# A change to a kernel

A Trainium2 kernel in raw Bass. Each change is traced through the code before it is run; then its result is given, and at the end why.

## The inputs

From the reference program:

~~~python
D_MODEL = 1024
BATCH = 1
SEQ = 512
DEPTH = 2
CHUNK = 64
N_META = 16
N_A = DEPTH // 2
N_B = DEPTH - N_A
D_FF = 2816
POOL_WINDOWS = (2, 4, 8, 16)
N_POOL_GROUPS = len(POOL_WINDOWS)
POOL_GROUP = D_MODEL // N_POOL_GROUPS
N_HEADS = 8
QK_NOPE = 64
QK_ROPE = 32
V_HEAD = 64
KV_RANK = 256
Q_RANK = 384
ROPE_THETA = 10000.0
Q_BLOCK = 128
EPS = 1e-6
DEPTH_2 = 1
HEAD_DIM = 64
W_ATTN = N_HEADS * HEAD_DIM
C_CONF = D_MODEL // 2
CONF_WIDTH = 31
C_SC = D_MODEL // 2
SC_WIDTH = 3
N_BRANCH = 3
D_FF_2 = ((8 * D_MODEL + 2) // 3 + 255) // 256 * 256
BLOCK_Q = 128
SPLIT_SIZES = (W_ATTN, W_ATTN, W_ATTN, C_CONF, C_CONF, C_SC, C_SC, C_SC, N_BRANCH * D_MODEL)
SPLIT_IDX = tuple(int(i) for i in np.cumsum(SPLIT_SIZES)[:-1])
N_IN = int(sum(SPLIT_SIZES))
_drawn_inputs = setup_inputs
def setup_inputs(seed=0):
    out = dict(first_inputs(seed))
    for name, value in second_inputs(seed + 1).items():
        if name != "x":
            out[name + "_2"] = value
    return out
def setup_inputs(seed=0):
    import zlib
    import numpy as np
    out = dict(_drawn_inputs(seed))
    spreads = {}
    factors = {'kv_in_norm': 3.573,
     'kv_latent_norm': 3.584,
     'q_latent_norm': 4.994,
     'q_norm_g_2': 7.58,
     'k_norm_g_2': 7.648,
     'conf_dw_b_2': 5.107,
     'conf_ln_g_2': 3.375,
     'conf_ln_b_2': 8.0,
     'gate_b_2': 8.0}
    for name, (base, spread) in spreads.items():
        noise = np.random.default_rng([zlib.crc32(name.encode()), seed]).standard_normal(out[name].shape)
        drawn = base * np.exp(spread * noise) if base else spread * noise
        out[name] = __import__('jax').numpy.asarray(drawn.astype(out[name].dtype))
    for name, factor in factors.items():
        out[name] = (out[name] * factor).astype(out[name].dtype)
    return out
~~~

## The kernel

This version passes the check below. Parts that the changes do not touch are left out, as marked.

~~~python
from contextlib import ExitStack
import numpy as np
import concourse.bass as bass
from concourse import mybir
F32 = mybir.dt.float32
F32R = mybir.dt.float32r
ALU = mybir.AluOpType
ACT = mybir.ActivationFunctionType
AX_X = mybir.AxisListType.X
P = 128
D = 1024
KD = D // P
SEQ = 512
NT = SEQ // P
NMETA = 16
T1 = SEQ + NMETA
HALF = T1 // 2
FF = 2816
PAIRS = (2, 3, 3, 3)
FMAX = 2 * max(PAIRS)
KP = KD // 2
NH, DN, DR, DV = 8, 64, 32, 64
DQK = DN + DR
HROWS = 6 * NH
RKV, RQ = 256, 384
KKV, KQ = RKV // P, RQ // P
# ... lines 27 to 31 left out
CT = CW // P
CONV, SCW = 31, 3
BRANCHES = (0, 2, 1)
RING = 5
RAW = 6
UW = 1024
# ... lines 38 to 43 stand in the diff
C_MAIN = 6 * P
BAND = 2 * P
ZSTEP = P - POOL_W[-1]
TAB_Q, TAB_KEY = range(2)
GAIN = {}
for _n, _k in (("ffn1_norm", 16), ("mix_norm", 16), ("ffn2_norm", 16), ("pool_scale", 8),
# ... lines 50 to 57 left out
        self.value, self.slot, self.known = {}, {}, False
# ... lines 59 to 67 left out
    def at(self, eng, name):
        return self.value[eng, name] if self.known else 1
# ... lines 70 to 84 left out
def units():
# ... lines 86 to 90 left out
    def ffn(f):
        for part, pairs in enumerate(PAIRS):
            st = f"gu{f}{part}"
            for it in range(pairs):
                base, order = len(out), turns(part, it)
# ... lines 96 to 123 left out
U0 = {}
# ... lines 125 to 140 left out
for _u, _unit in enumerate(UNITS):
    if _unit.raw is None:
        for _what, _i in _unit.add:
            if _what == "raw":
                USERS[_i].append(_u)
    else:
        USERS[_unit.raw].append(_u)
    ADDS.append((ADDS[-1] if ADDS else 0) + (_unit.raw is not None and _u not in BY_DVE))
    SLOT_ADDS.append((SLOT_ADDS[_u - RING] if _u >= RING else 0) + (_unit.raw is not None and _u not in BY_DVE))
def landed(r):
    return 16 * (r // RAW + 1)
def down_steps(n, dg, part):
# ... lines 153 to 170 stand in the diff
    after = {"z": 3, "r": 1, "o": 1}
    order = [quarters.pop(0)]
    for hd in range(NH):
        for what, n in after.items():
            order.append((what, hd))
            order += quarters[:n]
            del quarters[:n]
    return order + quarters
def program(nc, w, out, C):
    C.start()
    at = C.at
    ctx = ExitStack()
    with ctx:
        def sem(name):
            return ctx.enter_context(nc.semaphore(name))
        top = [nc.sbuf_base if not callable(nc.sbuf_base) else nc.sbuf_base()]
        limit = nc.sbuf_usable_end if not callable(nc.sbuf_usable_end) else nc.sbuf_usable_end()
        def place(name, shape, dt=F32, at=None):
            size = int(np.prod(shape[1:])) * 4
            size = (size + 31) // 32 * 32
            if at is None:
                at = top[0]
                top[0] += size
                assert top[0] <= limit, (name, top[0], limit)
            return nc.alloc_sbuf_tensor_at(name, list(shape), dt, offset=at)
# ... lines 196 to 200 left out
        top[0] = (top[0] + 31) // 32 * 32
        raw = place("raw", [P, RAW, UW])
        wH = place("wH", [P, RING, UW], F32R)
        wS_at = top[0]
        wL = place("wL", [P, RING, UW], F32R)
# ... lines 206 to 215 left out
        ss = place("ss", [P, T1])
# ... lines 217 to 219 left out
        t2 = place("t2", [P, 2, T1])
        m = place("m", [P, 2, T1])
        sq = place("sq", [P, 2, T1])
        small = place("small", [P, 16 + 3 * NH])
        zx = zone(3 * CT * SEQ * 8 + KD * SEQ * 8)
        zs = zone(KD * SEQ * 4)
# ... lines 226 to 245 left out
        xL = place("xL", [P, KD, SEQ], F32R, zx + 3 * CT * SEQ * 8 + KD * SEQ * 4)
        za = zx
        clat = place("clat", [P, KKV, T1], F32, zs)
        krope = place("krope", [P, T1], F32, zs + KKV * T1 * 4)
        tab = place("tab", [P, 2, T1], F32, zs + 3 * T1 * 4)
        kept_at = zs + (KD * SEQ - 6 * HALF) * 4
# ... lines 252 to 265 stand in the diff
        assert zb >= zv + (NT + 1) * NH * DV * 4 + 2 * SEQ * 4
        kcat = place("kcat", [P, NH, T1], F32, zb)
        pT = place("pT", [P, 2, NT, SEQ], F32, zb + NH * T1 * 4)
        prob = place("prob", [P, 4, T1], F32, z1 + 4 * T1 * 4)
        hbw = CONV - 1 + SEQ
        scw = SCW - 1 + SEQ
        zk = za + 2 * CT * SEQ * 4
        zc = zk + 2 * CT * SEQ * 4
        hb = place("hb", [P, CT, hbw], F32, za + (2 * CT * SEQ - CT * hbw) * 4)
# ... lines 275 to 322 left out
        ps = ctx.enter_context(nc.psum_tensor("ps", [P, 2 * SLOTS, BANK], F32))
# ... lines 324 to 329 left out
        def pairs(ap):
            return ap.rearrange("p (c n) -> p c n", c=2)
        def slot(name, T):
            s = C.slot.get(name, 0)
            return ps[:, 2 * s:2 * s + 2, 0:HALF] if T == T1 else ps[:, 2 * s, 0:T]
        def like(ap, T):
# ... lines 336 to 341 stand in the diff
            return ap.bitcast(F32)
        def gcol(name, k):
            if name == "block2":
                return gblk[:, k:k + 1]
            if name.endswith("norm1"):
                name, k = name[:-1], k + KD
# ... lines 348 to 353 left out
        dve_done = sem("dve_done")
        act_done = sem("act_done")
# ... lines 356 to 374 left out
        def _(sp):
            def load_x(k):
                sp.dma_start(h[:, k:k + 2, :], w["tokens"][:, k:k + 2, :]).then_inc(s_x[k // 2], 16)
            def load(src):
                r = next_load[0]
                next_load[0] += 1
                if r >= RAW:
                    for u in USERS[r - RAW]:
                        if UNITS[u].raw is None:
                            sp.wait_ge(dve_done, at("dve", f"sum:{u}"))
                        else:
                            sp.wait_ge(h_done, u + 1)
                            if u in BY_DVE:
                                sp.wait_ge(dve_done, at("dve", f"low:{u}"))
# ... lines 389 to 391 left out
                sp.dma_start(raw[:, r % RAW, 0:n].rearrange("p (a b) -> p a b", a=src.shape[1]),
                             src).then_inc(raw_in[r % RAW], 16)
# ... lines 394 to 424 left out
            sp.wait_ge(dve_done, at("dve", f"up:gu1{len(PAIRS) - 1}:{PAIRS[-1] - 1}"))
# ... lines 426 to 436 left out
            sp.wait_ge(dve_done, at("dve", f"up:gu3{len(PAIRS) - 1}:{PAIRS[-1] - 1}"))
# ... lines 438 to 461 left out
            for k in range(KD):
                sp.wait_ge(dve_done, at("dve", f"h:f4out:{k}"))
# ... lines 464 to 479 left out
        def _(pe):
            owner = [None] * SLOTS
            count = [0]
            def done(ins, name):
                ins.then_inc(pe_done, 1)
                C.tick("pe", name)
# ... lines 486 to 491 left out
            def group(name, reader=None, s=None):
                if s is None:
                    s = ahead(0)
                    count[0] += 1
                free(s)
                owner[s] = reader or ("dve", "rd:" + name)
                C.slot[name] = s
                return s
            def product(s, T, wcol, sl, rhs, start, stop):
                aH_, aL_ = rhs
                parts = [(0, HALF), (HALF, T1)] if T == T1 else [(0, T)]
                wh, wl = wH[:, sl, wcol:wcol + P], wL[:, sl, wcol:wcol + P]
                for n, (lhs, r) in enumerate(((wh, aH_), (wh, aL_), (wl, aH_))):
                    for c, (a, b) in enumerate(parts):
                        ins = nc.tensor.matmul(ps[:, 2 * s + c, 0:b - a], lhs, r[:, a:b],
                                               start=start and n == 0, stop=stop and n == 2,
                                               skip_group_check=True)
                return ins
            def weights(u):
                if UNITS[u].raw is None or u in BY_DVE:
                    pe.wait_ge(dve_done, at("dve", f"low:{u}"))
                else:
                    pe.wait_ge(h_done, u + 1)
                    pe.wait_ge(lo_in[u % RING], 16 * SLOT_ADDS[u])
# ... lines 516 to 574 left out
            def ffn(f):
# ... lines 576 to 580 left out
                for part, n in enumerate(PAIRS):
                    st = f"gu{f}{part}"
                    for it in range(n):
# ... lines 584 to 589 left out
                        for i, p in enumerate(turns(part, it)):
# ... lines 591 to 603 left out
                            elif p == 7:
                                s = x
                                pe.wait_ge(act_done, at("act", f"{st}:{it}:c6"))
                            else:
                                s = x
                            for j in range(2):
                                if p == 4:
                                    pe.wait_ge(dve_done, at("dve", f"{st}:{it}:u22{j}"))
                                for k in range(KP):
                                    if part == 0 and it == 1 and j == 0 and p in (4, 5, 6, 7):
                                        pe.wait_ge(dve_done, at("dve", f"x{p}:f{f}:{k}"))
# ... lines 615 to 617 left out
                                    for q, (lhs, rhs) in enumerate(((wh, xh), (wh, xl), (wl, xh))):
                                        ins = nc.tensor.matmul(ps[:, 2 * s + j, 0:TH], lhs, rhs,
                                                               start=p in (1, 5, 2) and k == q == 0,
                                                               stop=p in (2, 3, 4) and k == KP - 1 and q == 2,
                                                               skip_group_check=True)
# ... lines 623 to 627 left out
                    order = (3 - x, 1, 2, x)
                    for dg in range(2):
                        sl = []
                        for js in down_steps(n, dg, part):
                            for j in js:
                                weights(u + dg * n + j)
                            for d in range(4):
                                if js[0] == 0:
                                    sl.append(group(f"{st}:{4 * dg + d}", None, order[d]))
                                for fl in range(2 * js[0], 2 * js[-1] + 2):
                                    j, e = fl // 2, fl % 2
                                    if dg == 0 and d == 0 and e == 0:
                                        pe.wait_ge(dve_done, at("dve", f"gu{f}{part}:{j}:lo"))
# ... lines 641 to 648 left out
            def transposed(dst, src, n):
                return nc.tensor.transpose(dst, src, ident[0:n, 0:n])
# ... lines 651 to 654 left out
            def maps(t, gs):
                if t not in sl:
                    sl[t] = group(f"zt:{t}", ("act", f"zt:{t}"))
                for g in gs:
                    for a in range(2):
                        k = 2 * g + a
                        if t == 0:
                            pe.wait_ge(dve_done, at("dve", f"xl:pool:{k}"))
                        c = (g % 2 * 2 + a) * 2 * P
                        wh, wl = (x[:, (U0["pool"] + g // 2) % RING, c:c + 2 * P] for x in (wH, wL))
                        xh, xl = (x[:, k, ztok[t]] for x in (xH0, xL0))
                        for n, (lhs, r) in enumerate(((xh, wh), (xh, wl), (xl, wh))):
                            ins = nc.tensor.matmul(ps[:, 2 * sl[t] + g // 2, g % 2 * 2 * P:(g % 2 + 1) * 2 * P],
                                                   lhs, r, start=a == 0 and n == 0, stop=a == 1 and n == 2,
                                                   skip_group_check=True)
                if g == len(POOL_W) - 1:
                    done(ins, f"zt:{t}")
            last = len(POOL_W) - 1
# ... lines 673 to 676 left out
            pe.wait_ge(dve_done, at("dve", f"ss:pool:{KD - 1}"))
# ... lines 678 to 686 left out
            for d in range(KD):
                s = group(f"pool:{d}")
                band = bands[:, d // 2, :]
                for t, (o, end) in enumerate(zout):
                    if d == 0:
                        pe.wait_ge(act_done, at("act", f"zt:{t}"))
                    b0 = (P if t else 0) + o - ztok[t].start
# ... lines 694 to 701 left out
            for j in range(4):
                weights(U0["dkv"] + j)
                for d in range(3):
                    for a in range(2):
                        k = 2 * j + a
                        if d == 0:
                            pe.wait_ge(dve_done, at("dve", f"xl:dkv:{k}"))
# ... lines 709 to 716 left out
            for j in range(3):
                s = group(f"dq:{j}")
                weights(U0["dq"] + j)
                for k in range(KD):
                    if j == 0:
                        pe.wait_ge(dve_done, at("dve", f"xl:dq:{k}"))
# ... lines 723 to 727 left out
            for d in range(4):
                s = group(f"uk:{d}", ("act", f"kplain{2 * d + 1}"))
                for k in range(KKV):
                    if d == 0:
                        pe.wait_ge(dve_done, at("dve", f"cnl:{k}"))
# ... lines 733 to 736 left out
            weights(U0["uv"])
            for t in range(NT + 1):
                s = group(f"uv:{t}")
                a = NMETA + t * P if t < NT else 0
                sl_ = U0["uv"] % RING
                for k in range(KKV):
                    wh, wl = (x[:, sl_, k * 512:(k + 1) * 512] for x in (wH, wL))
                    ch, cl = (x[:, k, a:a + P] for x in (cnH, cnL))
                    for n, (lhs, r) in enumerate(((ch, wh), (ch, wl), (cl, wh))):
# ... lines 746 to 801 stand in the diff
                    group(f"{stage}:{2 * n + f}")
                if f == 0:
                    weights(u + e)
                s = C.slot[f"{stage}:{2 * n + f}"]
                for k in ks:
                    if kwait and f == 0:
                        pe.wait_ge(dve_done, at("dve", f"xl:{kwait}:{4 * e + k}"))
                    ins = product(s, SEQ, k * 2 * P + f * P, (u + e) % RING, xs(4 * e + k),
# ... lines 810 to 816 left out
            def mpair(u, stage, n, kwait=None):
                for e in range(2):
                    for ks in ((range(3), [3]) if kwait and e else (range(4),)):
                        for f in range(2):
                            quarter(u, stage, n, e, f, kwait, ks)
            def head_stats(n):
                for f in range(2 * n, 2 * n + 2):
                    pe.wait_ge(dve_done, at("dve", f"sql:qk:{f}"))
                    for e, part in enumerate((sqH, sqL)):
                        ins = nc.tensor.matmul(ps[0:2 * NH, 1, :], maskR[:, 0, f * 2 * NH:(f + 1) * 2 * NH],
                                               part[:, f % 2, :], start=f == e == 0, stop=f == NH - 1 and e == 1,
                                               skip_group_check=True)
                    done(ins, f"st:qk:{f}")
            def head_scales(a, b):
                for f in range(a, b):
                    pe.wait_ge(dve_done, at("dve", "hr" if f < 3 else f"qkn{f - 3}"))
                    done(nc.tensor.matmul(ps[:, f % 3 * 2 + 3, :], headsR[0:HROWS, f * P:(f + 1) * P],
                                          hscale[0:HROWS, :], start=True, stop=True), f"hr:{f}")
            for n in range(4):
# ... lines 836 to 842 left out
                if n == 2:
                    s = group("rcol")
                    for t in range(NT):
                        ins = nc.tensor.matmul(ps[:, 2 * s, t:t + 1], rs[0:1, t * P:(t + 1) * P],
                                               ones[0:1, 0:1], start=t == 0, stop=t == NT - 1,
                                               skip_group_check=True)
                    done(ins, "rcol")
            sl = [group(f"v:{t}") for t in range(NT)]
            for j in range(4):
                weights(U0["v"] + j)
                for t in range(NT):
                    for a in range(2):
                        k = 2 * j + a
                        wh, wl = (x[:, (U0["v"] + j) % RING, a * 512:(a + 1) * 512] for x in (wH, wL))
# ... lines 857 to 866 left out
                if j == 1:
                    pe.wait_ge(act_done, at("act", "heads"))
                if j:
                    head_scales(3 * j - 3, min(3 * j, NH))
            def logits(hd):
                pe.wait_ge(act_done, at("act", f"qpad{hd}"))
                if hd == 0:
                    pe.wait_ge(dve_done, at("dve", f"qkn{NH - 1}"))
                if hd:
                    pe.wait_ge(dve_done, at("dve", f"rd:o2:{hd - 1}"))
                for j in reversed(range(NT)):
# ... lines 878 to 881 left out
                    done(nc.tensor.matmul(b[:, 0:P], maskR[:, 0, :], maskR[:, 1, :], start=False, stop=False,
                                          skip_group_check=True), f"z{hd}:{j}")
            def sums(hd):
                for j in reversed(range(NT)):
                    b = ps[:, 2 * j + 1, :]
                    pe.wait_ge(dve_done, at("dve", f"sp{hd}:{j}"))
                    ins = nc.tensor.matmul(b[:, 0:SEQ - j * P], ntri, spl(j), start=False, stop=j == NT - 1,
                                           skip_group_check=True)
                    if later(j):
                        pe.wait_ge(dve_done, at("dve", f"later{hd}:{j}"))
# ... lines 892 to 895 left out
            def values(hd):
                b = ps[:, 2 * NT - 1, :]
                for j in reversed(range(NT)):
                    pe.wait_ge(act_done, at("act", f"a{hd}:{j}"))
# ... lines 900 to 914 left out
            for turn, b in enumerate(BRANCHES):
                for p in range(4):
# ... lines 917 to 919 left out
                    for e in range(2):
                        s = group(f"y{b}:{2 * p + e}")
                        for k in range(CT):
                            if p == 0 and e == 0:
                                pe.wait_ge(dve_done, at("dve", f"{ready[b]}{k}"))
# ... lines 925 to 934 left out
            for p in range(4):
                u = U0["wo2"] + 2 * p
                sl = [group(f"wo2:{2 * p}"), group(f"wo2:{2 * p + 1}")]
                for e in range(2):
                    weights(u + e)
                    for f in range(2):
                        for k in range(4):
                            if p == 0 and f == 0:
                                pe.wait_ge(dve_done, at("dve", f"mgl{4 * e + k}"))
# ... lines 944 to 951 left out
        def _(act):
            def fn(ins, *names):
                ins.then_inc(act_done, 1)
                C.tick("act", *names)
            def on_dve(name):
                act.wait_ge(dve_done, at("dve", name))
            def on_pe(name):
                act.wait_ge(pe_done, at("pe", name))
# ... lines 960 to 976 left out
            def after(stage, j, name):
                high(U0[stage] + j + RING, name)
# ... lines 979 to 1107 left out
            def ffn(f, own_gain, p=None, gain=None):
                T = ftok(f)
                kept_back = None
                for part, n in enumerate(PAIRS):
# ... lines 1112 to 1121 left out
                    for dg in range(2):
                        steps = down_steps(n, dg, part)
# ... lines 1124 to 1178 left out
            for k in range(KKV):
                on_dve("ss:dkv:7")
                act.wait_ge(act_done, at("act", f"clat{k}"))
# ... lines 1182 to 1196 left out
            for hd in range(NH):
                on_pe(f"uk:{hd // 2}")
                r = hd % 2 * DN
                fn(nc.scalar.activation(pairs(kcat[0:DN, hd, :]), slot(f"uk:{hd // 2}", T1)[r:r + DN],
                                        ACT.Copy), f"kplain{hd}")
            after("uk", 0, "uk:3")
            on_dve("var:cq")
            fn(nc.scalar.activation(sd[:, 0:SEQ], var[:, 0:SEQ], ACT.Abs_reciprocal_sqrt), "sd:cq")
# ... lines 1205 to 1234 stand in the diff
                    on_dve(f"h:f3:{d}")
                    plain_block(3, d, ("ffn2_norm1",))
                    square(3, d)
            for k in range(KP):
                scaled_block(3, k, ("ffn2_norm1",))
            ffn(3, ("ffn2_norm1",), "final")
            for n in range(4):
                after("qk", 2 * n, f"qk:u{U0['qk'] + 2 * n}")
                after("qk", 2 * n + 1, f"qk:{2 * n + 1}")
# ... lines 1244 to 1264 left out
            def query(hd):
                on_dve(f"qz{hd}")
                if hd == 0:
                    fn(nc.scalar.activation(maskR[:, 0, :], ident, ACT.Copy))
                    fn(nc.scalar.activation(maskR[:, 1, :], mask, ACT.Copy))
                r = slice(hd % 2 * DV, hd % 2 * DV + DV)
                fn(nc.scalar.activation(qpad[r, :], q2[r, hd // 2, :], ACT.Copy), f"qpad{hd}")
            def softplus(hd):
# ... lines 1273 to 1275 left out
                for j in reversed(range(NT)):
                    act.wait_ge(act_done, at("act", f"abs{hd}:{j}"))
                    fn(nc.scalar.activation(spl(j), spl(j), ACT.Exp, scale=-1.0), f"exp{hd}:{j}")
                for j in reversed(range(NT)):
                    act.wait_ge(act_done, at("act", f"exp{hd}:{j}"))
                    fn(nc.scalar.activation(spl(j), spl(j), ACT.Ln, bias=ones[:, 0:1]), f"ln{hd}:{j}")
            query(0)
            behind = None
            for what, *at_ in blend_order() + [("end",)]:
# ... lines 1285 to 1298 left out
                if behind is not None:
# ... lines 1300 to 1302 left out
                    behind = None
                if what in ("cf", "sc"):
# ... lines 1305 to 1307 left out
                    if what == "cf" and n % 2 and e == f == 1:
                        behind = 2 * n
            def layer_norm(p):
# ... lines 1311 to 1319 left out
                elif p == 3:
                    for c in range(CT):
                        on_dve(f"ln:{c}")
                        fn(nc.scalar.activation(hbn[:, c % 2, 0:SEQ], lnt[:, c % 2, 0:SEQ], ACT.Silu,
                                                bias=gcol("conf_ln_b_2", c), scale=gcol("conf_ln_g_2", c)),
                           f"hbn{c}")
                        act.wait_ge(act_done, at("act", f"hbn{c}"))
                        fn(nc.scalar.activation(hbH[:, c, :], hbn[:, c % 2, 0:SEQ], ACT.Copy), f"hbh{c}")
            for turn, b in enumerate(BRANCHES):
                for p in range(4):
# ... lines 1330 to 1332 left out
                    for e in range(2):
                        d = 2 * p + e
                        on_dve(f"rd:gate{b}:{d}")
                        fn(nc.scalar.activation(t2[:, e, 0:SEQ], t1[:, e, 0:SEQ], ACT.Sigmoid,
                                                bias=gcol("gate_b_2", b * KD + d)), f"sig{b}:{d}")
# ... lines 1338 to 1359 left out
        def _(dve):
            V = nc.vector
            def do(ins, *names):
                ins.then_inc(dve_done, 1)
                C.tick("dve", *names)
            def own(name=None):
                dve.wait_ge(dve_done, at("dve", name) if name else C.here("dve"))
            def on_act(name):
                dve.wait_ge(act_done, at("act", name))
            def on_pe(name):
                dve.wait_ge(pe_done, at("pe", name))
# ... lines 1371 to 1407 left out
            def after(stage, j, name):
                sums(U0[stage] + j + RING, name)
                lows(U0[stage] + j + RING)
# ... lines 1411 to 1632 left out
            def ffn(f, own_gain, p=None, gain=None):
                T = ftok(f)
                for part, n in enumerate(PAIRS):
# ... lines 1636 to 1643 left out
                    last = part == len(PAIRS) - 1
                    st = f"dn{f}{part}"
                    for d in range(KD):
                        name = f"{st}:{d}"
                        dg = d // 4
                        steps = down_steps(n, dg, part)
# ... lines 1650 to 1675 left out
            cols = {n: gains[:, GAIN[n][0]:GAIN[n][0] + KD] for n in ("final_norm", "mix_norm_g_2")}
# ... lines 1677 to 1740 left out
            for k in range(KKV):
                on_act(f"cnh:{k}")
                do(V.tensor_tensor(cnL[:, k, :], clat[:, k, :], f32(cnH[:, k, :]), ALU.subtract), f"cnl:{k}")
            for k in range(KQ):
                if k == 2:
                    scales("dq", SEQ)
                    add_square("cq", 0, SEQ)
                    add_square("cq", 1, SEQ)
                on_act(f"cqh:{k}")
                do(V.scalar_tensor_tensor(cqL[:, k, 0:SEQ], slot(f"dq:{k}", SEQ), gcol("q_latent_norm", k),
# ... lines 1751 to 1807 stand in the diff
                do(V.tensor_tensor(x2[:, d, :], slot(f"wo:{d}", SEQ), x2[:, d, :], ALU.add),
                   f"rd:wo:{d}", f"h:f3:{d}")
                if d % 2:
                    after("wo", d // 2, f"wo:{d}")
                if d:
                    plain_block(3, d - 1, ("ffn2_norm1",))
# ... lines 1814 to 1904 left out
            def sc(n):
# ... lines 1906 to 1928 left out
                        own()
                elif part == 2:
                    for e in range(2):
                        do(V.tensor_tensor(hcr[:, 2 * p + e, :], t1[:, e, 0:SEQ], m[:, e, 0:SEQ], ALU.mult),
                           f"hcr{2 * p + e}")
            ahead = {"z": 2, "r": 4, "o": 4}
# ... lines 1935 to 1940 stand in the diff
                    hd, = at_
                    for j in reversed(range(NT)):
                        on_act(f"ln{hd}:{j}")
                        do(V.scalar_tensor_tensor(spl(j), ps[:, 2 * j + 1, 0:SEQ - j * P], 0.0, spl(j),
                                                  ALU.max, ALU.add), f"sp{hd}:{j}")
                        if j == NT - 1:
                            C.also("dve", f"later{hd}:{j - 1}")
                        elif j:
# ... lines 1949 to 1964 left out
                if behind:
# ... lines 1966 to 1968 left out
                    behind = None
# ... lines 1970 to 1973 left out
                if what in ("cf", "sc"):
                    n, e, f = at_
                    taps(ahead[since])
                    if e == f == 1:
                        behind = (what, n)
# ... lines 1979 to 2083 left out
    for n, (_, k) in GAIN.items():
# ... lines 2085 to 2104 left out
    C = Counts()
    build(C)
    C.known = True
# ... lines 2108 to 2110 left out
~~~

## The check

Each version is built for the chip and then run in the instruction-level simulator with its race detector on. The run must end, and the outputs must be finite and agree with the reference within bounds. A version can fail by a data race, a semaphore race, a deadlock, NaN or inf, wrong values, a read of memory that it has not written, or a refusal by the build. The simulator fills memory that was never written with NaN and refuses most reads of bytes that still belong to an earlier tile. The race detector takes semaphore waits and drains, with what follows from them, as order. Queue order serves between TensorE's matmuls and transposes, except in the row-tile case below; on another engine it does not order a compute instruction's write after an earlier compute instruction's read, whatever the distance. It also counts as data races, when nothing orders them, two engines on one PSUM bank and 32-partition quadrant, reads included; two matmuls from different row tiles of one tiling mode into one bank and quadrant; and two Pool instructions in which different Q7 cores both read or both write the same 16 partitions, the cores being counted from each operand's start partition. A wait on an engine's compute instruction covers its earlier compute instructions. Most reads of SBUF or PSUM bytes last written under another tensor's name are refused, padding included.

## Change 1, to the kernel above

~~~diff
--- before.py
+++ after.py
@@ -38,6 +38,7 @@
 SLOTS = 4
 BANK = 512
 NEG = -1.0e30
+MROW, KMETA = 2 * NMETA, 6 * NMETA
 TURN = (3, 1, 2, 0)
 POOL_W = (2, 4, 8, 16)
 C_ID, C_NTRI, C_NONE, C_ONE, C_HEAD, C_MASK = (i * P for i in range(6))
@@ -153,18 +154,24 @@
     if dg and part == len(PAIRS) - 1:
         return [(j,) for j in range(n - 2)] + [(n - 2, n - 1)]
     return [(j,) for j in range(n)]
+LAG = 3
+META_BANKS, MLA_BANKS = (0, 1), (2, 3, 4, 5, 6, 7)
+WO_AHEAD = 3
 def mla_order():
     steps = [(h, i) for h in range(NH) for i in range(NT)]
-    order = []
-    for s in range(len(steps) + 3):
-        if s < len(steps):
-            order.append(("S",) + steps[s])
-        if s >= 3:
-            hd, i = steps[s - 3]
-            if i == 2 and hd:
-                order.append(("V", hd - 1, 0))
-            order.append(("T",) + steps[s - 3])
-    return order + [("V", NH - 1, 0)]
+    queries = {(0, 0): 1, (0, 1): 2, (0, 2): 3, (1, 1): 4, (2, 1): 5, (3, 1): 6, (4, 1): 7}
+    order = [("Q", 0, 0)]
+    for n, (hd, i) in enumerate(steps):
+        order.append(("S", hd, i))
+        if n >= LAG:
+            order.append(("T",) + steps[n - LAG])
+        if i == 1 and hd >= 2:
+            order.append(("V", hd - 2, 0))
+        if (hd, i) in queries:
+            order.append(("Q", queries[hd, i], 0))
+    last = NH - 1
+    return order + [("T", last, 1), ("V", last - 1, 0), ("T", last, 2), ("T", last, 3), ("W", 0, 0), ("W", 1, 0),
+                    ("V", last, 0), ("W", 2, 0)]
 def blend_order():
     quarters = [(st, n, e, f) for st, pairs in (("cf", 4), ("sc", 6)) for n in range(pairs)
                 for e in range(2) for f in range(2)]
@@ -252,14 +259,14 @@
         kept = place("kept", [P, 3, 2, HALF], F32, kept_at)
         cqH = place("cqH", [P, KQ, SEQ], F32R, za)
         cqL = place("cqL", [P, KQ, SEQ], F32R, za + KQ * SEQ * 4)
-        oH = place("oH", [P, NH // 2, SEQ], F32R, za)
-        oL = place("oL", [P, NH // 2, SEQ], F32R, za + NH // 2 * SEQ * 4)
+        oH = place("oH", [P, NH // 2, SEQ], F32R, zs)
+        oL = place("oL", [P, NH // 2, SEQ], F32R, zs + NH // 2 * SEQ * 4)
         zq = za + NH * SEQ * 4
         qcat = place("qcat", [P, NH, SEQ], F32, zq)
         zv = zq + NH * SEQ * 4
         vreal = place("vreal", [P, NT, NH * DV], F32, zv)
-        vmeta = place("vmeta", [P, NH * DV], F32, zv + NT * NH * DV * 4)
-        pmT = place("pmT", [P, 2, SEQ], F32, zv + (NT + 1) * NH * DV * 4)
+        vmeta = place("vmeta", [P, NH * DV], F32R, zv + NT * NH * DV * 4)
+        pmT = place("pmT", [P, 2, SEQ], F32R, zv + (NT + 1) * NH * DV * 4)
         cnH = place("cnH", [P, KKV, T1], F32R, zq)
         cnL = place("cnL", [P, KKV, T1], F32R, zq + KKV * T1 * 4)
         zb = zs - (NH * T1 + 2 * NT * SEQ) * 4
@@ -336,6 +343,10 @@
             return pairs(ap) if T == T1 else ap
         def halves(s, T):
             return ps[:, 2 * s:2 * s + 2, 0:T // 2]
+        def scores(hd, i):
+            b = C.slot.get(f"mla:S{hd}:{i}", 0)
+            w = NMETA + (i + 1) * P
+            return ps[:, b:b + (w + BANK - 1) // BANK, :].rearrange("p b n -> p (b n)")[:, 0:w]
         def flat(s):
             return ps[:, 2 * s:2 * s + 2, :].rearrange("p c n -> p (c n)")
         def f32(ap):
@@ -746,56 +757,104 @@
                         ins = nc.tensor.matmul(ps[:, 2 * s, :], lhs, r, start=k == 0 and n == 0,
                                                stop=k == KKV - 1 and n == 2, skip_group_check=True)
                 done(ins, f"uv:{t}")
-            for j in range(4):
-                weights(U0["uq"] + j)
-                for e in range(2):
-                    s = group(f"uq:{2 * j + e}")
+            readers = [owner[b // 2] for b in range(2 * SLOTS)]
+            ring = [0]
+            def clear(b):
+                if readers[b]:
+                    eng, ev = readers[b]
+                    pe.wait_ge({"dve": dve_done, "act": act_done}[eng], at(eng, ev))
+            def banks(name, reader, n=1):
+                if n == 2:
+                    ring[0] += ring[0] % 2
+                b = MLA_BANKS[ring[0] % len(MLA_BANKS)]
+                ring[0] += n
+                for x in range(b, b + n):
+                    clear(x)
+                    readers[x] = reader
+                C.slot[name] = b
+                return ps[:, b, :], ps[:, min(b + 1, 2 * SLOTS - 1), :]
+            def meta_bank(hd):
+                return ps[0:NMETA, META_BANKS[hd % 2], :]
+            def wo_part(d, ks):
+                j, e = d // 2, d % 2
+                if ks[0] == 0:
+                    weights(U0["wo"] + j)
+                for k in ks:
+                    ins = product(C.slot[f"wo:{d}"], SEQ, k * 2 * P + e * P, (U0["wo"] + j) % RING,
+                                  (oH[:, k, 0:SEQ], oL[:, k, 0:SEQ]), k == 0, k == NH // 2 - 1)
+                return ins
+            for what, hd, i in mla_order():
+                name = f"mla:{what}{hd}:{i}"
+                w = NMETA + (i + 1) * P
+                if what == "Q":
+                    u = U0["uq"] + hd // 2
+                    if hd % 2 == 0:
+                        weights(u)
+                    b0, _ = banks(f"uq:{hd}", ("dve", f"rd:uq:{hd}"))
                     for k in range(KQ):
-                        if j == 0 and e == 0:
+                        if hd == 0:
                             pe.wait_ge(dve_done, at("dve", f"rd:dq:{k}"))
-                        ins = product(s, SEQ, k * 2 * P + e * P, (U0["uq"] + j) % RING,
-                                      (cqH[:, k, 0:SEQ], cqL[:, k, 0:SEQ]), k == 0, k == KQ - 1)
-                    done(ins, f"uq:{2 * j + e}")
-            for what, hd, i in mla_order():
-                s = group(f"mla:{what}{hd}:{i}", {"S": ("act", f"mla:e{hd}:{i}"),
-                                                  "T": ("act", f"mla:t{hd}:{i}")}.get(what))
-                b0, b1 = ps[:, 2 * s, :], ps[:, 2 * s + 1, :]
+                        wh, wl = (t[:, u % RING, k * 2 * P + hd % 2 * P:k * 2 * P + (hd % 2 + 1) * P]
+                                  for t in (wH, wL))
+                        for n, (lhs, r) in enumerate(((wh, cqH), (wh, cqL), (wl, cqH))):
+                            ins = nc.tensor.matmul(b0, lhs, r[:, k, 0:SEQ], start=k == n == 0,
+                                                   stop=k == KQ - 1 and n == 2, skip_group_check=True)
+                    done(ins, f"uq:{hd}")
+                    continue
+                if what == "W":
+                    if hd == 0:
+                        pe.wait_ge(dve_done, at("dve", f"ol{NH - 3}"))
+                        clear(META_BANKS[0])
+                        C.slot["wo:0"] = META_BANKS[0] // 2
+                    else:
+                        ring[0] += ring[0] % 2
+                        banks(f"wo:{hd}", ("dve", f"rd:wo:{hd}"))
+                        C.slot[f"wo:{hd}"] //= 2
+                    wo_part(hd, range(NH // 2 - 1))
+                    continue
                 if what == "S":
+                    b0, b1 = banks(name, ("act", f"mla:e{hd}:{i}"), 2 if w > BANK else 1)
                     if i == 0:
                         pe.wait_ge(act_done, at("act", f"kcat{hd}"))
                         pe.wait_ge(dve_done, at("dve", f"qcat{hd}"))
                     q = qcat[:, hd, i * P:(i + 1) * P]
-                    nc.tensor.matmul(b1[:, 0:NMETA], q, kcat[:, hd, 0:NMETA], start=True, stop=True)
-                    ins = nc.tensor.matmul(b0[:, BANK - (i + 1) * P:BANK], q,
-                                           kcat[:, hd, NMETA:NMETA + (i + 1) * P], start=True, stop=True)
+                    if w > BANK:
+                        nc.tensor.matmul(b1[:, 0:w - BANK], q, kcat[:, hd, BANK:w], start=True, stop=True)
+                    n = min(w, BANK)
+                    ins = nc.tensor.matmul(b0[:, 0:n], q, kcat[:, hd, 0:n], start=True, stop=True)
                 elif what == "T":
                     pe.wait_ge(dve_done, at("dve", f"mla:p{hd}:{i}"))
-                    src = prob[:, (hd * NT + i) % 4, :]
-                    w0 = BANK - (i + 1) * P
+                    b0, _ = banks(name, ("act", f"mla:t{hd}:{i}"))
+                    n = (hd * NT + i) % 4
+                    if i == 0:
+                        clear(META_BANKS[hd % 2])
+                        readers[META_BANKS[hd % 2]] = "dve", f"mla:l{hd}"
+                    transposed(meta_bank(hd)[:, i * P:(i + 1) * P], prob[:, n, 0:NMETA], P)
                     for j in range(i + 1):
-                        transposed(b0[:, j * P:(j + 1) * P], src[:, w0 + j * P:w0 + (j + 1) * P], P)
-                    ins = transposed(b1[0:NMETA, 0:P], src[:, BANK:BANK + NMETA], P)
+                        ins = transposed(b0[:, j * P:(j + 1) * P], prob[:, n, NMETA + j * P:NMETA + (j + 1) * P], P)
                 else:
                     pe.wait_ge(act_done, at("act", f"mla:t{hd}:{NT - 1}"))
+                    b0, _ = banks(name, ("dve", f"ol{hd}"))
                     cols = slice(hd // 2 * P, (hd // 2 + 1) * P)
                     for j in range(NT):
                         nc.tensor.matmul(b0[:, j * P:], vreal[:, j, cols], pT[:, hd % 2, j, j * P:],
                                          start=j == 0, stop=False, skip_group_check=True)
-                    ins = nc.tensor.matmul(b0[:, :], vmeta[:, cols], pmT[:, hd % 2, :], start=False, stop=True,
+                    pe.wait_ge(act_done, at("act", f"mla:h{hd}"))
+                    pe.wait_ge(dve_done, at("dve", f"mla:l{hd}"))
+                    ins = nc.tensor.matmul(b0, vmeta[0:KMETA, cols], pmT[0:KMETA, hd % 2, :],
+                                           start=False, stop=True,
                                            skip_group_check=True)
-                done(ins, f"mla:{what}{hd}:{i}")
+                done(ins, name)
+            pe.wait_ge(dve_done, at("dve", f"ol{NH - 1}"))
+            used = [C.slot[f"wo:{d}"] for d in range(WO_AHEAD)]
+            used.append(6 - sum(used))
+            for d in range(KD):
+                if d >= WO_AHEAD:
+                    group(f"wo:{d}", None, used[d % SLOTS])
+                else:
+                    owner[used[d]] = "dve", f"rd:wo:{d}"
+                done(wo_part(d, range(NH // 2 - 1 if d < WO_AHEAD else 0, NH // 2)), f"wo:{d}")
             count[0] = 0
-            for j in range(4):
-                weights(U0["wo"] + j)
-                for e in range(2):
-                    s = group(f"wo:{2 * j + e}")
-                    for k in range(NH // 2):
-                        if j == 0 and e == 0:
-                            pe.wait_ge(dve_done, at("dve", f"ol{2 * k}"))
-                            pe.wait_ge(dve_done, at("dve", f"ol{2 * k + 1}"))
-                        ins = product(s, SEQ, k * 2 * P + e * P, (U0["wo"] + j) % RING,
-                                      (oH[:, k, 0:SEQ], oL[:, k, 0:SEQ]), k == 0, k == NH // 2 - 1)
-                    done(ins, f"wo:{2 * j + e}")
             ffn(3)
             def quarter(u, stage, n, e, f, kwait=None, ks=range(4)):
                 if e == 0:
@@ -1205,30 +1264,49 @@
             for hd in range(NH):
                 fn(nc.scalar.activation(kcat[DN:P, hd, :], krope[DN:P, :], ACT.Copy), f"kcat{hd}")
             after("uv", 0, "uv:4")
-            for j in range(4):
-                after("uq", j, f"uq:{2 * j + 1}")
-            for what, hd, i in mla_order():
+            def exponential(hd, i):
+                w = NMETA + (i + 1) * P
+                st = (hd * NT + i) % 2
+                on_dve(f"mla:m{hd}:{i}")
+                fn(nc.scalar.activation(t2[:, st, 0:w], scores(hd, i), ACT.Exp,
+                                        bias=small[:, 4 * st:4 * st + 1],
+                                        accum_out=small[:, 4 * st + 1:4 * st + 2]), f"mla:e{hd}:{i}")
+            def meta_copy(hd, g):
+                fn(nc.scalar.activation(pmT[g * MROW:g * MROW + NMETA, hd % 2, :],
+                                        ps[0:NMETA, META_BANKS[hd % 2], :], ACT.Copy),
+                   f"mla:h{hd}" if g else f"mla:hi{hd}")
+            waiting, copies = None, []
+            for what, hd, i in mla_order() + [("end", 0, 0)]:
                 s = C.slot.get(f"mla:{what}{hd}:{i}", 0)
-                lo = BANK - (i + 1) * P
-                st = (hd * NT + i) % 2
+                if waiting and what != "T":
+                    exponential(*waiting)
+                    waiting = None
                 if what == "S":
-                    on_dve(f"mla:m{hd}:{i}")
-                    fn(nc.scalar.activation(t2[:, st, lo:T1], flat(s)[:, lo:T1], ACT.Exp,
-                                            bias=small[:, 4 * st:4 * st + 1],
-                                            accum_out=small[:, 4 * st + 1:4 * st + 2]), f"mla:e{hd}:{i}")
+                    waiting = hd, i
+                elif what == "Q":
+                    if hd % 2 and hd < NH - 1:
+                        after("uq", hd // 2, f"uq:{hd}")
                 elif what == "T":
                     on_pe(f"mla:T{hd}:{i}")
                     if hd >= 2:
                         on_pe(f"mla:V{hd - 2}:0")
                     fn(nc.scalar.activation(pT[:, hd % 2, 0:i + 1, i * P:(i + 1) * P],
-                                            ps[:, 2 * s, 0:(i + 1) * P].rearrange("p (j q) -> p j q", j=i + 1),
-                                            ACT.Copy))
-                    fn(nc.scalar.activation(pmT[0:NMETA, hd % 2, i * P:(i + 1) * P], ps[0:NMETA, 2 * s + 1, 0:P],
+                                            ps[:, s, 0:(i + 1) * P].rearrange("p (j q) -> p j q", j=i + 1),
                                             ACT.Copy), f"mla:t{hd}:{i}")
-                else:
-                    on_pe(f"mla:V{hd}:{i}")
+                    if waiting:
+                        exponential(*waiting)
+                        waiting = None
+                        if copies:
+                            meta_copy(*copies.pop(0))
+                    if i == NT - 1:
+                        copies.extend(((hd, 0), (hd, 2)))
+                        while hd == NH - 1 and copies:
+                            meta_copy(*copies.pop(0))
+                elif what == "V":
+                    on_pe(f"mla:V{hd}:0")
                     r = slice(hd % 2 * DV, hd % 2 * DV + DV)
-                    fn(nc.scalar.activation(oH[r, hd // 2, 0:SEQ], ps[r, 2 * s, :], ACT.Copy), f"oh{hd}")
+                    fn(nc.scalar.activation(oH[r, hd // 2, 0:SEQ], ps[r, s, :], ACT.Copy), f"oh{hd}")
+            after("uq", 3, f"uq:{NH - 1}")
             for j in range(4):
                 after("wo", j, f"wo:{2 * j + 1}")
                 for d in (2 * j, 2 * j + 1):
@@ -1751,57 +1829,84 @@
                                           f32(cqH[:, k, 0:SEQ]), ALU.mult, ALU.subtract), f"rd:dq:{k}")
             add_square("cq", 2, SEQ)
             latent_scales("cq", RQ, SEQ)
-            do(V.memset(vmeta[:, :], 0.0))
-            do(V.memset(pmT[:, :, :], 0.0))
+            do(V.memset(f32(vmeta[:, :]), 0.0))
+            do(V.memset(f32(pmT[:, :, :]), 0.0))
             own()
             for t in range(NT + 1):
                 on_pe(f"uv:{t}")
                 if t < NT:
                     do(V.tensor_copy(vreal[:, t, :], slot(f"uv:{t}", SEQ)), f"rd:uv:{t}")
                 else:
-                    do(V.tensor_copy(vmeta[0:NMETA, :], slot(f"uv:{t}", SEQ)[0:NMETA]), f"rd:uv:{t}")
+                    vm = slot(f"uv:{t}", SEQ)[0:NMETA]
+                    for g in range(2):
+                        do(V.tensor_copy(vmeta[g * MROW:g * MROW + NMETA, :], vm))
+                    own()
+                    do(V.tensor_tensor(vmeta[2 * MROW:2 * MROW + NMETA, :], vm, f32(vmeta[0:NMETA, :]), ALU.subtract),
+                       f"rd:uv:{t}")
                 if t == 1:
                     latent_rsqrt("cq", SEQ)
                     own()
                     do(V.tensor_tensor(ss[:, 0:SEQ], tab[:, TAB_Q, NMETA:], rl[:, 0:SEQ], ALU.mult))
             own()
-            for hd in range(NH):
+            def query(hd):
                 on_pe(f"uq:{hd}")
-                do(V.tensor_tensor(qcat[:, hd, 0:SEQ], slot(f"uq:{hd}", SEQ), ss[:, 0:SEQ], ALU.mult),
+                do(V.tensor_tensor(qcat[:, hd, 0:SEQ], ps[:, C.slot.get(f"uq:{hd}", 0), :], ss[:, 0:SEQ], ALU.mult),
                    f"rd:uq:{hd}", f"qcat{hd}")
             order = mla_order()
             steps = [(hd, i) for what, hd, i in order if what == "S"]
             def normalise(n):
                 hd, i = steps[n]
-                lo = BANK - (i + 1) * P
+                w = NMETA + (i + 1) * P
                 rec = small[:, 4 * (n % 2) + 2:4 * (n % 2) + 3]
                 on_act(f"mla:e{hd}:{i}")
                 do(V.reciprocal(rec, small[:, 4 * (n % 2) + 1:4 * (n % 2) + 2]))
                 if n >= 4:
                     on_pe(f"mla:T{steps[n - 4][0]}:{steps[n - 4][1]}")
                 own()
-                do(V.tensor_scalar(prob[:, n % 4, lo:T1], t2[:, n % 2, lo:T1], rec, None, ALU.mult),
+                do(V.tensor_scalar(prob[:, n % 4, 0:w], t2[:, n % 2, 0:w], rec, None, ALU.mult),
                    f"mla:p{hd}:{i}")
+            def meta_low(hd):
+                on_act(f"mla:hi{hd}")
+                if hd >= 2:
+                    on_pe(f"mla:V{hd - 2}:0")
+                do(V.tensor_tensor(pmT[MROW:MROW + NMETA, hd % 2, :], ps[0:NMETA, META_BANKS[hd % 2], :],
+                                   f32(pmT[0:NMETA, hd % 2, :]), ALU.subtract), f"mla:l{hd}")
+            def head_low(hd):
+                r = slice(hd % 2 * DV, hd % 2 * DV + DV)
+                on_act(f"oh{hd}")
+                do(V.tensor_tensor(oL[r, hd // 2, 0:SEQ], ps[r, C.slot.get(f"mla:V{hd}:0", 0), :],
+                                   f32(oH[r, hd // 2, 0:SEQ]), ALU.subtract), f"ol{hd}")
+            behind = []
             for what, hd, i in order:
-                s = C.slot.get(f"mla:{what}{hd}:{i}", 0)
                 n = hd * NT + i
-                if what == "S":
-                    lo = BANK - (i + 1) * P
+                if what == "Q":
+                    query(hd)
+                elif what == "S":
+                    w = NMETA + (i + 1) * P
+                    s = scores(hd, i)
                     on_pe(f"mla:S{hd}:{i}")
-                    do(V.memset(flat(s)[0:P // 2, BANK - P // 2:BANK], NEG))
+                    do(V.memset(s[0:P // 2, w - P // 2:w], NEG))
                     own()
-                    do(V.tensor_reduce(small[:, 4 * (n % 2):4 * (n % 2) + 1], flat(s)[:, lo:T1], AX_X, ALU.max,
+                    do(V.tensor_reduce(small[:, 4 * (n % 2):4 * (n % 2) + 1], s, AX_X, ALU.max,
                                        negate=True), f"mla:m{hd}:{i}")
                     if n:
                         normalise(n - 1)
+                    for low_part, at_ in behind:
+                        low_part(at_)
+                    behind = []
                 elif what == "T":
                     if (hd, i) == steps[-3]:
                         normalise(len(steps) - 1)
-                else:
-                    on_act(f"oh{hd}")
-                    r = slice(hd % 2 * DV, hd % 2 * DV + DV)
-                    do(V.tensor_tensor(oL[r, hd // 2, 0:SEQ], ps[r, 2 * s, :], f32(oH[r, hd // 2, 0:SEQ]),
-                                       ALU.subtract), f"ol{hd}", f"rd:mla:V{hd}:0")
+                    if i == NT - 1:
+                        if hd == NH - 1:
+                            meta_low(hd)
+                        else:
+                            behind.append((meta_low, hd))
+                elif what == "V":
+                    if hd >= NH - 2:
+                        head_low(hd)
+                    else:
+                        behind.append((head_low, hd))
             for d in range(KD):
                 on_pe(f"wo:{d}")
                 own()
@@ -1935,6 +2040,7 @@
             since = "z"
             behind = None
             gates = None
+            hd = 0
             for what, *at_ in blend_order() + [("end",)]:
                 since = what if what in ahead else since
                 if what == "r":
~~~

### Trace

1. The hunks, in diff order.
 - Constants: MROW = 32, KMETA = 96.
 - `mla_order`: interleaves Q (query), S, T, V, W, with LAG 3; adds META_BANKS (0, 1) and MLA_BANKS 2..7.
 - Placement: `oH`/`oL` go from `za` to `zs`; `vmeta`/`pmT` become F32R.
 - `scores`: a contiguous view of 144..528 columns from one or two banks.
 - PE: per-bank `readers` and `ring`, meta transposes into bank 0 or 1, V's meta matmul over 96 rows behind `mla:h`/`mla:l` waits, and `wo` begun early.
 - ACT: delayed exponentials, a `copies` list of meta copies, `oh` per bank.
 - DVE: three-part `vmeta`, `query`, `meta_low`, `head_low`, a `behind` list.
 - Blend loop: `hd = 0`.

2. The generated order. There are 32 steps. The start is Q0, S00, Q1, S01, Q2, S02, Q3, S03, T00, S10, T01, S11, T02, Q4. A middle stretch for head hd: T(hd,3) sits at step 4hd+6, directly behind S(hd+1,2). T(hd+1,0) follows S(hd+1,3), and T(hd+1,1) follows S(hd+2,0). V(hd) follows S(hd+2,1) and its T. The last trips are S(7,2), T(6,3), S(7,3), T(7,0), and then the tail: T(7,1), V6, T(7,2), T(7,3), W0, W1, V7, W2. No S remains after T(7,0).

3. Placement. `oH` and `oL` take 8192 bytes each, all 16384 of `zs`. There, `clat` is 0..4224, `krope` 4224..6336, `tab` 6336..10560. Could `oh5` (partitions 64..127, bytes 4096..6144) overwrite `krope` before ACT's last `kcat7` read? V5 comes after S(7,0), which has `pe.wait_ge(act_done, at("act", f"kcat{hd}"))`, and ACT awaits V5, so that read is ordered. `tab` is last read, in the lines printed, for `ss`, and DVE's `own()` follows. Which buffers `plain_block(3, ...)` writes is in omitted lines.

4. Meta layout. `vmeta` rows 0..15 and 32..47 hold the rounded value and rows 64..79 the residue. `pmT` has high at 0, low at 32, high at 64. The 96-row product therefore gives hi·hi, hi·lo and lo·hi, and the gap rows are zero from the memsets. Each DVE subtract has one PSUM input and one SBUF input, and the Trainium skill's PSUM page allows at most one tensor input from PSUM. Starts at 0, 32 and 64 are quadrant starts.

5. Scores. For i = 0, w = 144 in one bank; for i = 3, w = 528, with 512 columns in b0 and 16 in b1. `ring[0] += ring[0] % 2` makes the pair (2,3), (4,5) or (6,7), so the flattened view is right. The memset covers columns 464..527, the same last 64 keys as before. The reader `mla:e` releases both banks, and that exponential waits for `mla:m`, itself behind the memset. No collision appears here.

6. Double buffers. Exponential n writes `t2[:, n % 2]` after `mla:m` of step n. DVE ran `normalise(n-2)` under S n-1, before that event, so the old reader is finished. `normalise` also waits on `mla:e`, which protects `small`. `prob` slot n % 4 waits for T of step n-4.

7. Do ACT and DVE read a meta bank at once? ACT reads it for `mla:hi` and again for `mla:h`; DVE's `meta_low` waits only for `hi`. For hd = 0: T(0,3) pushes (0,0) and (0,2). T(1,0) runs `exponential(1,3)` and then pops (0,0), giving `hi0`. DVE runs `meta_low(0)` at the end of S(1,3). T(1,1) first runs `exponential(2,0)`, which waits on `mla:m2:0`, later on DVE than `meta_low(0)`; then (0,2) is popped. The second read is thus ordered after `meta_low`. The same spacing holds while an S precedes the T, that is for heads 0..5. Reuse of the bank by T(2,0) comes after V0, which waits on `mla:h0`.

8. Does V(hd) always find `mla:h{hd}` already issued on ACT? For hd = 0, the pop at T(1,1) is at step 8 and V0 is at step 9, so yes. Head 5: T(5,3) is step 26, T(6,0) pops (5,0) at step 27, T(6,1) pops (5,2) at step 28 behind S(7,0), and V5 is at step 29. That holds too.

9. Head 6 by hand, on ACT.
 - S(7,2): `waiting = (7,2)`. T(6,3): exponential(7,2), `copies` empty, then `copies.extend(((6,0),(6,2)))`.
 - S(7,3): `waiting = (7,3)`. T(7,0): exponential(7,3), `waiting = None`, pop (6,0), which is `hi6`.
 - T(7,1): `waiting` is None. The pop is nested: `if waiting:` encloses `if copies: meta_copy(*copies.pop(0))`. Nothing is popped, and `copies` is still [(6,2)].
 - V6: `on_pe(f"mla:V{hd}:0")`; ACT waits for PE's V6.
 - T(7,2): no pop. T(7,3): the `while hd == NH - 1 and copies` loop pops (6,2), (7,0), (7,2). Only here is `mla:h6` issued.

10. PE at V6: after the four `vreal` matmuls it runs `pe.wait_ge(act_done, at("act", f"mla:h{hd}"))` with hd = 6. In the known pass this is ACT's count at the copy issued in T(7,3). ACT stands earlier, at its V6 wait for `pe_done` to cover `mla:V6:0`, and PE increments that only by `done(ins, name)` after the meta matmul. Could the waits resolve through a lower count? ACT's counter rises by one per `fn`, and `h6` lies beyond `oh6` and the T(7,2) and T(7,3) copies, so no earlier value reaches it. Is there an alternative tick for `mla:h6`? The name is `f"mla:h{hd}" if g else f"mla:hi{hd}"`, so only g = 2 supplies it. PE waits for ACT and ACT waits for PE: a closed cycle independent of timing.

11. Remaining places. DVE's `meta_low(6)` runs under S(7,3) and gets `hi6`, so it does not block; DVE then stalls at `head_low(6)` behind `oh6`. The W parts and the last `wo` groups come after V6 on PE and are never reached. On the way to V6, `pmT` writes are guarded: `meta_low` waits V(hd-2), and ACT's T waits V(hd-2) before the meta copies. `hd = 0` in the blend loop resets a Python name that the new order's last entry, W2, would leave at 2.

12. Weighing. The cycle at V6 is certain on every schedule. Possible overlaps of `zs` with ffn 3 blocks lie after it and rest on unseen lines, and no race was found in the printed lines before it. The forecast is a hang: PE at V6 waiting for `mla:h6`, with ACT waiting for V6.

Verdict before the run: it deadlocks (chance of passing: 4 in 100).

### Result

The version deadlocked.

~~~text
DeadlockException: Deadlock detected!
simulate(): machine quiescent with 7 timeline(s) still parked — deadlock:
  Core 0: ACT waits for PE, PE waits for ACT.
  Core 0: ACT is stuck at I-22418 (Activation, kernel.py:1308): pe_done (Sem113) is 687 and must be >= 688. PE I-12431 (Matmult, kernel.py:844) would add 1, but comes 1 instruction after I-12430, where PE is stuck; 609 more instructions would add to it.
  Core 0: PE is stuck at I-12430 (EventSemaphore, just before kernel.py:844): act_done (Sem115) is 459 and must be >= 463. ACT I-22418 (Activation, kernel.py:1308) would add 1, but ACT is stuck at it; 446 more instructions would add to it.
  Core 0: SP is stuck at I-931 (EventSemaphore, just before kernel.py:403): hi_done (Sem111) is 307 and must be >= 308. ACT I-22433 (Activation, kernel.py:1035) would add 1, but comes 11 instructions after I-22418, where ACT is stuck; 267 more instructions would add to it.
  Core 0: PL is stuck at I-1958 (DMACopy, kernel.py:487): negated_done (Sem112) is 160 and must be >= 161. ACT I-22432 (Activation, kernel.py:1034) would add 1, but comes 10 instructions after I-22418, where ACT is stuck; 171 more instructions would add to it.
  Core 0: DVE is stuck at I-27178 (TensorTensor, kernel.py:1877): act_done (Sem115) is 459 and must be >= 460. ACT I-22418 (Activation, kernel.py:1308) would add 1, but ACT is stuck at it; 446 more instructions would add to it.
~~~

## Trying a fix

Steps 9 and 10 found this cycle. PE I-12430 is the `mla:h6` wait in V6, needing `act_done` 463 against 459; ACT I-22418 is the `oh6` copy, needing `pe_done` 688 against 687. DVE waits for 460, `oh6`. The copy must precede ACT's V6, ordered after `meta_low`.

~~~diff
--- before.py
+++ after.py
@@ -1273,4 +1273,6 @@
                                         accum_out=small[:, 4 * st + 1:4 * st + 2]), f"mla:e{hd}:{i}")
             def meta_copy(hd, g):
+                if g:
+                    on_dve(f"mla:l{hd}")
                 fn(nc.scalar.activation(pmT[g * MROW:g * MROW + NMETA, hd % 2, :],
                                         ps[0:NMETA, META_BANKS[hd % 2], :], ACT.Copy),
@@ -1297,6 +1299,6 @@
                         exponential(*waiting)
                         waiting = None
-                        if copies:
-                            meta_copy(*copies.pop(0))
+                    if copies:
+                        meta_copy(*copies.pop(0))
                     if i == NT - 1:
                         copies.extend(((hd, 0), (hd, 2)))
~~~

T(7,1) now pops (6,2), so `mla:h6` precedes ACT's V6. In the tail no exponential separates `meta_low` from the second copy, hence the wait for `mla:l{hd}`, which keeps heads 6 and 7 from reading one bank on two engines. That wait cannot close a cycle: `meta_low` needs only `hi` and an older V. The remaining risk is the overlap of `oH` and `oL` in `zs` with ffn 3 blocks on unseen lines. Chance of passing: 82 in 100.

The patched version passed the check.

The run confirms that the cycle is gone; the patched version was not run on a chip. The patch cures the fault and gives up no part of the change. Neither hunk was tested alone; for heads 0..5 the added wait repeats order that the exponential already gave. "`meta_low` needs only `hi` and an older V" leaves out DVE's queue: `meta_low(7)` also stands behind `head_low(6)`, which needs `oh6`. The code shows no other place to mend.

## Why change 1 failed

The deciding rule, from the code, is that neither wait can be met before the other. Before the change, T issued the `pmT` copy just behind the `pT` copy, under `mla:t`, so V's wait for `mla:t{hd}:{NT - 1}` covered both and no list held a copy back.

The second rule is from the check: two engines may not read one PSUM bank and quadrant unordered. With only the pop moved, nothing printed would order ACT's second bank read against `meta_low(6)`; that version was not run.

A chip would hang too: the Trainium skill's page on debugging hangs lists unsatisfiable semaphore waits as a cause.

The trace in hindsight. The forecast of a deadlock was right, and steps 9 and 10 decided it. Step 7 stopped its bank check at heads 0..5. In the failing version's tail, `(7, 0)` and `(7, 2)` are popped together, so ACT's second read of bank 1 and `meta_low(7)` would be unordered; the hang comes first, and the patched version orders them by the wait for `mla:l{hd}`. Step 3 left open which buffers `plain_block(3, ...)` writes because the lines were left out; the failing run stopped before it, and the patched version ran through it and passed the check.

To carry over. When work is deferred through a list that is drained only inside a conditional, run the tail of the schedule by hand: where the condition stops holding, check that each deferred signal is still issued before its own engine waits on the consumer of that signal, and that any order which the condition's work supplied is still there.
